# A change to a kernel

A Trainium2 kernel in raw Bass. Each change is traced through the code before it is run; then its result is given, and at the end why.

## The inputs

From the reference program:

~~~python
D_MODEL = 1024
BATCH = 1
SEQ = 1024
DEPTH = 1
DEC_BATCH = 1
DEC_SEQ = 32
PAST_LEN = 512
CHUNK = 64
N_META = 16
Q_BLOCK = 128
META_PAD = Q_BLOCK - N_META
RET_HEADS = 4
RET_QK_DIM = D_MODEL // 8
RET_V_DIM = D_MODEL // 4
RET_QK_W = RET_HEADS * RET_QK_DIM
RET_V_W = RET_HEADS * RET_V_DIM
FOX_HEADS = 8
FOX_DIM = D_MODEL // 8
FOX_W = FOX_HEADS * FOX_DIM
D_FF = 4 * D_MODEL
ROPE_BASE = 10000.0
EPS = 1e-6
NEG_INF = -1e30
IN_SIZES = (RET_QK_W, RET_QK_W, RET_V_W, RET_V_W, FOX_W, FOX_W, FOX_W, FOX_HEADS, D_MODEL, D_MODEL)
IN_W = 2 * RET_QK_W + 2 * RET_V_W + 3 * FOX_W + FOX_HEADS + 2 * D_MODEL
kernel_name = "hybrid_retention_fox_stream_step"
_drawn_inputs = setup_inputs
def setup_inputs(seed: int = 0) -> dict:
    key = jax.random.key(seed)
    ks = jax.random.split(key, 20)
    nrm = jax.random.normal
    x_prompt = nrm(ks[0], (BATCH, SEQ, D_MODEL), jnp.float32)
    x_sample = nrm(ks[1], (DEC_BATCH, DEC_SEQ, D_MODEL), jnp.float32)
    state_ret = 0.3 * nrm(ks[2], (DEPTH, DEC_BATCH, RET_HEADS, RET_QK_DIM, RET_V_DIM), jnp.float32)
    cache_fox_k = nrm(ks[3], (DEPTH, DEC_BATCH, PAST_LEN, FOX_HEADS, FOX_DIM), jnp.float32)
    cache_fox_v = nrm(ks[4], (DEPTH, DEC_BATCH, PAST_LEN, FOX_HEADS, FOX_DIM), jnp.float32)
    b_forget = jnp.linspace(1.0, 5.0, FOX_HEADS, dtype=jnp.float32)[None, :] + 0.1 * nrm(ks[5], (DEPTH, FOX_HEADS), jnp.float32)
    cache_fox_logf = jax.nn.log_sigmoid(
        b_forget[:, None, None, :] + 0.5 * nrm(ks[6], (DEPTH, DEC_BATCH, PAST_LEN, FOX_HEADS), jnp.float32))
    meta_tokens = nrm(ks[7], (N_META, D_MODEL), jnp.float32)
    norm1_g = 1.0 + 0.02 * nrm(ks[8], (DEPTH, D_MODEL), jnp.float32)
    w_in = nrm(ks[9], (DEPTH, D_MODEL, IN_W), jnp.float32) * D_MODEL ** -0.5
    q_norm_g = 1.0 + 0.02 * nrm(ks[10], (DEPTH, FOX_DIM), jnp.float32)
    k_norm_g = 1.0 + 0.02 * nrm(ks[11], (DEPTH, FOX_DIM), jnp.float32)
    ret_gn_g = 1.0 + 0.02 * nrm(ks[12], (DEPTH, RET_V_W), jnp.float32)
    w_ret_out = nrm(ks[13], (DEPTH, RET_V_W, D_MODEL), jnp.float32) * RET_V_W ** -0.5
    w_fox_out = nrm(ks[14], (DEPTH, FOX_W, D_MODEL), jnp.float32) * FOX_W ** -0.5
    w_o = nrm(ks[15], (DEPTH, D_MODEL, D_MODEL), jnp.float32) * D_MODEL ** -0.5
    norm2_g = 1.0 + 0.02 * nrm(ks[16], (DEPTH, D_MODEL), jnp.float32)
    w_ff1 = nrm(ks[17], (DEPTH, D_MODEL, D_FF), jnp.float32) * D_MODEL ** -0.5
    w_ff2 = nrm(ks[18], (DEPTH, D_FF, D_MODEL), jnp.float32) * D_FF ** -0.5
    return {"x_prompt": x_prompt, "x_sample": x_sample, "state_ret": state_ret,
            "cache_fox_k": cache_fox_k, "cache_fox_v": cache_fox_v, "cache_fox_logf": cache_fox_logf,
            "meta_tokens": meta_tokens, "norm1_g": norm1_g, "w_in": w_in, "b_forget": b_forget,
            "q_norm_g": q_norm_g, "k_norm_g": k_norm_g, "ret_gn_g": ret_gn_g,
            "w_ret_out": w_ret_out, "w_fox_out": w_fox_out, "w_o": w_o, "norm2_g": norm2_g,
            "w_ff1": w_ff1, "w_ff2": w_ff2}
def setup_inputs(seed=0):
    import zlib
    import numpy as np
    out = dict(_drawn_inputs(seed))
    spreads = {}
    factors = {'q_norm_g': 186.898, 'ret_gn_g': 22.17, 'norm2_g': 9.279}
    for name, (base, spread) in spreads.items():
        noise = np.random.default_rng([zlib.crc32(name.encode()), seed]).standard_normal(out[name].shape)
        drawn = base * np.exp(spread * noise) if base else spread * noise
        out[name] = __import__('jax').numpy.asarray(drawn.astype(out[name].dtype))
    for name, factor in factors.items():
        out[name] = (out[name] * factor).astype(out[name].dtype)
    return out
~~~

## The kernel

This version passes the check below. Parts that the changes do not touch are left out, as marked.

~~~python
from contextlib import ExitStack
import concourse.bass as bass
from concourse import mybir
F32 = mybir.dt.float32
F32R = mybir.dt.float32r
ALU = mybir.AluOpType
ACT = mybir.ActivationFunctionType
AX = mybir.AxisListType
P = 128
D = 1024
KC = D // P
SEQ = 1024
NT = SEQ // P
NS = 32
NM = 16
NPAST = 512
NC = NPAST // P
TOUT = SEQ + NS
TALL = TOUT + NM
TPAD = (NT + 1) * P
NQ = NT + 1
FH = 8
RH = 4
RV = 256
# ... lines 25 to 28 left out
UNIT = 1024
NB = 2
MB = 6
def hybrid_step(nc, x_prompt, x_sample, state_ret, cache_k, cache_v, cache_logf, meta, norm1_g, w_in,
# ... lines 33 to 36 left out
    def sb(name, shape, dt=F32, stack=ctx):
        return stack.enter_context(nc.sbuf_tensor(name, shape, dt))
    def sem(name):
        return ctx.enter_context(nc.semaphore(name))
# ... lines 41 to 46 left out
    ck = cache_k.rearrange("l b t h d -> (l b t) (h d)")
    cv = cache_v.rearrange("l b t h d -> (l b t) (h d)")
# ... lines 49 to 59 left out
    pk = p_k.rearrange("l b t h d -> (l b t) (h d)")
    pv = p_v.rearrange("l b t h d -> (l b t) (h d)")
    plf = p_logf.rearrange("l b t h -> (l b t) h")
    sk = s_k.rearrange("l b t h d -> (l b t) (h d)")
    sv = s_v.rearrange("l b t h d -> (l b t) (h d)")
# ... lines 65 to 67 left out
    pq = dram("q_rows", (NM + SEQ, D))
    sq = dram("q_rows_sample", (NS, D))
    prv = dram("rv_rows", (NM + SEQ, D))
    srv = dram("rv_rows_sample", (NS, D))
    rot = dram("rotated", (8, P, TALL))
    gates = dram("gates", (3 * KC, P, TOUT))
    negc = dram("neg_cumsum", (FH, SEQ + NM + NPAST + NS))
    foxT = dram("fox_out_T", (KC, P, TOUT))
    retT = dram("ret_out_T", (KC, P, TOUT))
    hrow = dram("h_rows", (TOUT, D))
    xh = sb("act_hi", [P, KC, TPAD], F32R)
    xl = sb("act_lo", [P, KC, TPAD], F32R)
    raw = sb("w_raw", [P, 2, UNIT])
# ... lines 81 to 89 stand in the diff
    lsum = sb("row_sum", [P, 2])
    linv = sb("row_sum_inv", [P, 2])
    bfT = sb("b_forget_col", [FH, 1])
    def arena(sizes):
        with ExitStack() as s:
            return [sb(n, shape, dt, s) for n, shape, dt in sizes]
    xt, xn, g1, xsq = arena([("x_rows", [P, NQ, D], F32), ("xn_rows", [P, 2, D], F32), ("norm1_bc", [P, D], F32), ("x_squares", [P, 2, D], F32)])
    lfc, cosT, sinT, gq, gk, cst, crow, lfr, ncum, _, junk, lf, _, rows = arena([
        ("lf_tmp", [FH, 2, TALL], F32), ("cos", [P, TALL], F32), ("sin", [P, TALL], F32),
        ("gq_bc", [P, P], F32), ("gk_bc", [P, P], F32), ("cumsum", [FH, TALL + NPAST], F32),
# ... lines 100 to 115 stand in the diff
        ("rv_rows_sb", [P, NT, RV], F32), ("rv_rows_m", [NM, RV], F32), ("rv_rows_s", [NS, RV], F32),
        ("y_raw", [P, NQ, RV], F32), ("bn_stats", [P, NQ, 8], F32), ("ret_gate_T", [P, 2, TOUT], F32),
        ("attention_end", [P, 312], F32), ("sample_state", [P, RV], F32), ("rqT", [P, TALL], F32),
        ("rkT", [P, TALL], F32), ("decay", [P, 264], F32)])
    _, _, _, araw0, _, mtmp, _, araw1 = arena([
        ("stage_kept2", [P, 2, TALL], F32), ("merged_T_kept", [P, KC, TOUT], F32), ("ret_state_kept", [P, RV], F32),
        ("ret_out_back0", [P, 3, TOUT], F32), ("x_again_kept", [P, 3008], F32), ("gated", [P, 2, 352], F32),
        ("kept", [P, 1504], F32), ("ret_out_back1", [P, 3, TOUT], F32)])
    hsb, hn, xrow, g2, hsq = arena([("h_sb", [P, NQ, D], F32), ("hn_rows", [P, 2, D], F32),
                               ("x_again", [P, 2, NQ, 256], F32), ("norm2_bc", [P, D], F32), ("h_squares", [P, 2, D], F32)])
    yT, hback, yout, uh, ul, relu, usq = arena([
        ("y_T", [P, KC, TOUT], F32), ("h_back", [P, 2, D], F32), ("y_rows", [P, 2, D], F32),
        ("u_hi", [P, 4, TOUT], F32R), ("u_lo", [P, 4, TOUT], F32R), ("relu", [P, 2, 352], F32), ("u", [P, 2, 352], F32)])
    pt = ctx.enter_context(nc.psum_tensor("ps_turn", [P, 2, 512], F32))
    with ExitStack() as narrow:
        pd = narrow.enter_context(nc.psum_tensor("ps_dense", [P, NB, 512], F32))
        ps = narrow.enter_context(nc.psum_tensor("ps_scores", [P, 3 * 512], F32))
        po = narrow.enter_context(nc.psum_tensor("ps_out", [P, 512], F32))
    pm = ctx.enter_context(nc.psum_tensor("ps_mlp", [P, MB, 512], F32))
    w_in_s = [sem(f"w_landed{i}") for i in range(2)]
    w_hi_s = sem("w_hi_ready")
    w_lo_s = sem("w_lo_ready")
# ... lines 138 to 144 stand in the diff
    a_ssq = sem("ssq_ready")
    a_root = sem("root_ready")
    v_norm = sem("rows_normed")
    t_done = [sem("turned0"), sem("turned1")]
# ... lines 149 to 153 left out
    class At:
        def __init__(self, first, step=0, i=None):
            self.first, self.step, self.i = first, step, i
        def __add__(self, k):
            return At(self.first + k, self.step, self.i)
        def __sub__(self, k):
            return self + (-k)
        def mod(self, m):
            assert self.i is None or self.step % m == 0
            return self.first % m
        def times(self, m, plus=0):
            return At(self.first * m + plus, self.step * m, self.i).v
        @property
        def v(self):
            return self.first if self.i is None else self.i * self.step + self.first
# ... lines 169 to 172 left out
    U_GB, N_GB = U_TURN + 3 * FH, N_TURN + 9 * FH
# ... lines 174 to 183 left out
    ST_GB = ST_TURN + 64 * FH
# ... lines 185 to 187 left out
    def bank(n):
# ... lines 189 to 191 left out
    def load_unit(sp, u, src):
        wait(sp, w_lo_s, (u - 1).v)
        k = src.shape[1]
        sp.dma_start(raw[:, u.mod(2), :].rearrange("p (k m) -> p k m", k=k), src).then_inc(w_in_s[u.mod(2)], 16)
    def split_hi(act, u, n):
        act.wait_ge(w_in_s[u.mod(2)], At(u.first // 2, u.step // 2, u.i).times(16, 16))
# ... lines 198 to 203 left out
    def turned_piece(pe, n, us, c, w, part, hi=xh, lo=xl, kc=KC, m0=0, parts=3):
        if part == 0:
            wait(pe, bank_free, (n - ((MB if in_mlp(n) else NB) - 1)).v)
        width = UNIT // kc
        a, b = (x[:, us, :].rearrange("p (k m) -> p k m", m=width) for x in (wh, wl))
        each = 3 * kc // parts
        for x in range(part * each, (part + 1) * each):
            k = x // 3
            lhs, rhs = ((b, hi), (a, lo), (a, hi))[x % 3]
            mm = nc.tensor.matmul(bank(n)[:, 0:w], lhs[:, k, m0:m0 + P], rhs[:, k, c:c + w],
                                  start=(x == 0), stop=(x == 3 * kc - 1))
        if part == parts - 1:
            mm.then_inc(mm_done, 1)
    def turned_step(pe, n, us, c, w, **kw):
        turned_piece(pe, n, us, c, w, 0, parts=1, **kw)
    def strip_step(pe, n, u, i):
        wait(pe, bank_free, (n - 1).v)
        for k in range(KC):
# ... lines 222 to 224 left out
            for q, (lhs, rhs) in enumerate(((xh, b), (xl, a), (xh, a))):
                mm = nc.tensor.matmul(pd[:, n.mod(NB), 0:256], lhs[:, k, t], rhs,
                                      start=(k == 0 and q == 0), stop=(k == KC - 1 and q == 2))
        mm.then_inc(mm_done, 1)
    def link(dve, ins, chain):
        ins.then_inc(dch, 1)
        chain[0] = chain[0] + 1
        dve.wait_ge(dch, chain[0].v)
    def root_end(dve, w, scale, chain, c0=0):
# ... lines 234 to 236 left out
        link(dve, nc.vector.tensor_tensor(t, e, v, ALU.mult), chain)
        link(dve, nc.vector.tensor_scalar(e, t, -0.5, 1.5, ALU.mult, ALU.add), chain)
        link(dve, nc.vector.scalar_tensor_tensor(o, rr, scale, e, ALU.mult, ALU.mult), chain)
    def turn_rows_pe(pe, rows_ap, i, a_base, norm_base):
        pe.wait_ge(v_norm, norm_base + i + 1)
        for g in range(2):
            wait(pe, a_lo, a_base + max(2 * i + g - 1, 0))
            for c in range(4):
                mm = nc.tensor.transpose(pt[:, g, c * P:c * P + P],
                                         rows_ap[:, i % 2, (4 * g + c) * P:(4 * g + c + 1) * P], ident[:])
            mm.then_inc(t_done[g], 1)
    def resplit_hi(j, src):
        c, w = O3[j]
        for k in range(KC):
            nc.scalar.copy(xh[:, k, c:c + w], src[k][:, c:c + w]).then_inc(a_hi, 1)
    def resplit_lo(dve, j, src, base):
        c, w = O3[j]
        for k in range(KC):
            dve.wait_ge(a_hi, base + KC * j + k + 1)
            nc.vector.tensor_tensor(xl[:, k, c:c + w], src[k][:, c:c + w], xh[:, k, c:c + w], ALU.subtract).then_inc(a_lo, 1)
# ... lines 257 to 267 left out
    def turn_rows_act(act, i, t_base):
        for g in range(2):
            act.wait_ge(t_done[g], t_base[g] + i + 1)
            nc.scalar.copy(act_cols(xh, i, g), pt[:, g, :].rearrange("p (c t) -> p c t", c=4)).then_inc(a_hi, 1)
    def turn_rows_dve(dve, i, h_base):
        for g in range(2):
            dve.wait_ge(a_hi, h_base + 2 * i + g + 1)
            nc.vector.tensor_tensor(act_cols(xl, i, g), pt[:, g, :].rearrange("p (c t) -> p c t", c=4),
                                    act_cols(xh, i, g), ALU.subtract).then_inc(a_lo, 1)
    def att_groups():
        out = []
# ... lines 279 to 285 stand in the diff
        return out
    GROUPS = att_groups()
    PER_BANK = [sum(g[2] == b for g in GROUPS) for b in range(2)]
    T_ATT = [NQ + 1, NQ + 1]
    T_NORM2 = [T_ATT[b] + FH * PER_BANK[b] for b in range(2)]
# ... lines 291 to 295 left out
    NKEY = SEQ + NM
    def turn_prologue(q):
        if q < 2:
            return [(qrow[:, 4 * q + x, :], x * P, P) for x in range(4)], [(qT[:, 512 * q:512 * q + 512], 0, 512)]
        if q < 4:
            z = q - 2
# ... lines 302 to 336 stand in the diff
    D_GQ, D_COL = P, 2 * P
    C_KP, C_KM, C_KS, C_GP, C_GS = range(5)
    RT_GROUPS = [(e, [(e, 4 * z + x, P) for x in range(4)]) for e in range(2) for z in range(2)]
    RT_GROUPS.append((None, [(0, NT, P), (1, NT, P)]))
# ... lines 341 to 346 left out
    stored = sem("stored")
    unit_v = sem("rotated_ready")
    lf_raw = sem("logf_raw")
    lf_e = sem("logf_exp")
# ... lines 351 to 356 stand in the diff
    m_done = sem("max_done")
    e_done = sem("exp_done")
    p_done = sem("probs_ready")
# ... lines 360 to 389 left out
    def _(sp):
        sp.dma_start(ident[:], c_ident).then_inc(const_in, 16)
# ... lines 392 to 396 left out
        sp.dma_start(maskf[:], c_mask).then_inc(const_in, 16)
# ... lines 398 to 405 left out
        sp.dma_start(xt[NS:NS + NM, NT, :], meta).then_inc(x_in[NT], 16)
# ... lines 407 to 412 left out
        strip_units(At(U_STRIP + 2), slice(W_FQ + 256, W_FQ + 512))
        sp.wait_ge(a_lo, A_NORM1)
        for dst, src in ((crow[:], clf.rearrange("(c p) h -> p c h", p=P)), (gq[:], q_norm_g[0].partition_broadcast(P)),
                         (gk[:], k_norm_g[0].partition_broadcast(P)), (cosT[:], c_cos), (sinT[:], c_sin)):
            sp.dma_start(dst, src).then_inc(small_in, 16)
        for s in range(2, 4):
            strip_units(At(U_STRIP + 2 * s), slice(W_FQ + 256 * s, W_FQ + 256 * s + 256))
        for kind in range(1, 4):
            with sp.Fori(0, 2) as i:
                for s in range(2):
# ... lines 423 to 436 stand in the diff
        def turn_unit(h, q):
            load_unit(sp, At(U_TURN + 3 * h.first + q, 3 * h.step, h.i),
# ... lines 439 to 444 stand in the diff
        sp.wait_ge(stored, 12 * ST_STRIP)
        load_v(At(0))
        turn_unit(At(0), 2)
        def next_head(h):
            turn_unit(h + 1, 0)
            turn_unit(h + 1, 1)
            sp.wait_ge(s_done, h.times(9, 1))
# ... lines 452 to 455 left out
        with sp.Fori(0, FH // 2 - 1) as i:
            for b in range(2):
                next_head(At(b, 2, i))
        next_head(At(FH - 2))
# ... lines 460 to 463 left out
        def load_gate(x, kind):
            sp.wait_ge(bank_free, N_FOX + 3 * (x - 1))
            sp.dma_start(stage[:, x % 2, 0:TOUT], gates[3 * (x % 8) + kind]).then_inc(g_in[x % 2], 16)
        def load_ret_qk(r):
            for dst, src in ((rqT[:], rot[r]), (rkT[:], rot[RH + r]), (dec[:], c_decay[r])):
                sp.dma_start(dst, src).then_inc(ld_r, 16)
        def load_ret_v(r):
            c = slice(r * RV, r * RV + RV)
            for dst, src in ((rvrow[:], prv[NM:, c].rearrange("(i p) d -> p i d", p=P)), (rvm[:], prv[0:NM, c]),
                             (rvs[:], srv[:, c])):
                sp.dma_start(dst, src).then_inc(ld_rv, 16)
        def load_ret_gate(r):
            for dst, src in ((s0s[:], st_in[r]), (rgT[:, 0, :], gates[6 * r]), (rgT[:, 1, :], gates[6 * r + 3])):
                sp.dma_start(dst, src).then_inc(ld_s, 16)
# ... lines 478 to 483 left out
        sp.wait_ge(s_done, 9 * (FH - 1) + 1)
# ... lines 485 to 569 left out
    def _(pool):
        nc.gpsimd.memset(xt[:, NT, :], 0.0).then_inc(pad_ok, 1)
        def store_strip(s, prompt, sample, c, normed, n=None):
# ... lines 573 to 576 left out
            src = rows[:, s.mod(2)]
            pool.dma_start(prompt[NM:, c].rearrange("(i p) d -> p i d", p=P), src[:, 0:NT, :]).then_inc(stored, 16)
            pool.wait_ge(stored, s.times(ST_STRIP, 16))
            pool.dma_start(sample[:, c], src[0:NS, NT, :]).then_inc(stored, 16)
            pool.dma_start(prompt[0:NM, c], src[NS:NS + NM, NT, :]).then_inc(stored, 16)
            pool.wait_ge(stored, s.times(ST_STRIP, ST_STRIP))
        def store_logf():
            pool.wait_ge(s_read, 1)
            pool.dma_start(negc, ncum[:]).then_inc(lf_st, 16)
            pool.wait_ge(lf_r, 1)
            pool.dma_start(plf[NM:, :].rearrange("(i p) h -> p i h", p=P), lfr[:, 0:NT, :]).then_inc(lf_st, 16)
            pool.dma_start(slf, lfr[0:NS, NT, :]).then_inc(lf_st, 16)
            pool.dma_start(plf[0:NM, :], lfr[NS:NS + NM, NT, :]).then_inc(lf_st, 16)
# ... lines 590 to 601 left out
        with pool.Fori(0, FH // 2) as i:
            for b in range(2):
                h = At(b, 2, i)
                pool.wait_ge(unit_v, h.times(1, 1))
                pool.dma_start(row_of(rot, h), stage[:, b, :]).then_inc(stored, 16)
                pool.wait_ge(stored, h.times(64, ST_TURN + 16))
                pool.wait_ge(bank_free, h.times(9, N_TURN + 6))
                pool.dma_start(row_of(gates, h, 3, 0), stage[:, 1 - b, 0:TOUT]).then_inc(stored, 16)
                pool.wait_ge(stored, h.times(64, ST_TURN + 32))
                pool.wait_ge(o_read, h.times(9, O0 + 9))
                pool.dma_start(row_of(foxT, h), fst[:]).then_inc(stored, 16)
                pool.wait_ge(stored, h.times(64, ST_TURN + 48))
                pool.wait_ge(bank_free, h.times(9, N_TURN + 9))
                pool.dma_start(row_of(gates, h, 3, 1), stage[:, b, 0:TOUT]).then_inc(stored, 16)
# ... lines 616 to 618 left out
        def ret_head(r, gb):
            def store_gb(q):
                pool.wait_ge(bank_free, r.times(12, N_GB + 3 * q + 3))
                pool.dma_start(row_of(gates, r, 12, 3 * q + 2), stage[:, q % 2, 0:TOUT]).then_inc(stored, 16)
# ... lines 623 to 643 left out
        for s in range(4):
            c = slice(256 * s, 256 * s + 256)
            pool.wait_ge(bank_free, N_WO + NQ * (s + 1))
            pool.dma_start(hrow[0:SEQ, c].rearrange("(i p) d -> p i d", p=P), hsb[:, 0:NT, c]).then_inc(h_st, 16)
            pool.dma_start(hrow[SEQ:, c], hsb[0:NS, NT, c]).then_inc(h_st, 16)
# ... lines 649 to 652 left out
    def _(pe):
# ... lines 654 to 663 left out
        for j, (c, w) in enumerate(T3):
# ... lines 665 to 669 left out
        def logf_turns():
            pe.wait_ge(small_in, 80)
            for c in range(NC):
                mm = nc.tensor.transpose(pt[0:FH, 0, c * P:c * P + P], crow[:, c, :], ident[:])
            mm.then_inc(t_done[0], 1)
            pe.wait_ge(lf_ok, 1)
            for i in range(NQ):
                w = P if i < NT else NS + NM
                mm = nc.tensor.transpose(pt[0:w, 1, FH * i:FH * i + FH], lf[:, i * P:i * P + w], ident[0:FH, 0:FH])
            mm.then_inc(t_done[1], 1)
        for s in range(1, 4):
            strip(At(U_STRIP + 2 * s), At(N_STRIP + NQ * s))
            if s == 1:
                logf_turns()
        for kind in range(1, 4):
# ... lines 685 to 691 stand in the diff
            if j < 0:
                for src, c, n in turn_prologue(blocks)[0]:
# ... lines 694 to 702 stand in the diff
                pe.wait_ge(t_read[b], h.times(PER_BANK[b], T_READ0[b] + sum(x[2] == b for x in GROUPS[:g])))
        def scores(h, j):
            pe.wait_ge(s_read, h.times(9, S0 + j))
            if j == 0:
                turned_before(h, 6)
            if j < NT:
# ... lines 709 to 723 stand in the diff
            for g in step_groups(j)[:2]:
                tgroup(h, g)
        def weigh(h, j):
            gs = step_groups(j)
            for g in gs[2:]:
                tgroup(h, g)
            early = [b for g in gs[:2] for b in GROUPS[g][1]]
            turned_before(h, gs[:2][-1] + 1)
            if j == 0:
                pe.wait_ge(ld_v, h.times(64, 64))
# ... lines 734 to 746 stand in the diff
            c, w = (T3 if x == 0 else O3)[j]
            u = At(U_TURN + 3 * h.first + x, 3 * h.step, h.i)
            if p % 9 == 0:
                pe.wait_ge(w_lo_s, (u + 1).v)
            turned_piece(pe, At(N_TURN + 9 * h.first + p // 3, 9 * h.step, h.i), ring(u), c, w, p % 3)
        for head in range(FH):
# ... lines 753 to 770 left out
        def ret_a(r, c):
            c0, m = CH[c]
            if c:
                pe.wait_ge(r_ad, r.times(NCH, c))
                nc.tensor.matmul(ps[0:m, 0:m], rkT[:, c0:c0 + m], rqT[:, c0:c0 + m], start=True, stop=True)
            nc.tensor.transpose(pt[0:m, 0, 0:P], rkT[:, c0:c0 + m], ident[:]).then_inc(r_a, 1)
        def ret_b(r, c):
            c0, m = CH[c]
# ... lines 779 to 782 left out
            mm = nc.tensor.matmul(ps[:, 1024:1024 + RV], kd[0:m, c % 2, :], v, start=True, stop=True)
            if c == 0:
                mm.then_inc(r_b, 1)
            else:
                st = s0s if c == NCH - 1 else state
                nc.tensor.matmul(ps[0:m, 512:512 + RV], sTd[0:m, c % 2, 0:m], v, start=True, stop=False)
                nc.tensor.matmul(ps[0:m, 512:512 + RV], qg[:, c % 2, 0:m], st[:], start=False, stop=True).then_inc(r_b, 1)
# ... lines 790 to 796 left out
        def ret_head(r, fox):
# ... lines 798 to 812 left out
            for q, (e, tiles) in enumerate(RT_GROUPS):
                if q >= 2:
                    pe.wait_ge(r_tr, r.times(5, q - 1))
                for x, (ee, i, w) in enumerate(tiles):
                    mm = nc.tensor.transpose(pt[:, q % 2, P * x:P * x + w], yraw[0:w, i, ee * P:ee * P + P], ident[0:w, 0:w])
                mm.then_inc(r_t, 1)
# ... lines 819 to 866 left out
        def turn_y(i):
            w = P if i < NT else NS
            pe.wait_ge(bank_free, N_MLP + 7 * G_N + 12 + 8 * (third_of(i) + 1))
            for g in range(2):
                if i:
                    pe.wait_ge(y_rd, 2 * i + g - 1)
                for c in range(4):
                    mm = nc.tensor.transpose(pt[0:w, g, c * P:c * P + P], yT[:, 4 * g + c, i * P:i * P + w], ident[:])
                mm.then_inc(t_done[g], 1)
# ... lines 876 to 890 left out
    def _(act):
        def square1(i):
            act.wait_ge(x_in[i], 16 if i < NT else 32)
            wait(act, a_ssq, i - 1)
            nc.scalar.activation(xsq[:, i % 2, :], xt[:, i, :], ACT.Square, accum_out=stat[:, 0, i:i + 1]).then_inc(a_ssq, 1)
# ... lines 896 to 921 left out
        def log_gates():
            act.wait_ge(lf_raw, 1)
            nc.scalar.activation(lfc[:, 0, :], lfc[:, 1, :], ACT.Exp, scale=-1.0).then_inc(e_done, 1)
            act.wait_ge(e_done, 1)
            nc.scalar.activation(lfc[:, 1, :], lfc[:, 0, :], ACT.Ln, bias=1.0).then_inc(lf_e, 1)
        def logf_rows():
            act.wait_ge(t_done[1], NQ + 1)
            nc.scalar.copy(lfr[:, 0:NT, :], pt[:, 1, 0:NT * FH].rearrange("p (i h) -> p i h", h=FH)).then_inc(t_read[1], 1)
            nc.scalar.copy(lfr[0:NS + NM, NT, :], pt[0:NS + NM, 1, NT * FH:NQ * FH]).then_inc(lf_r, 1)
        def strip(s, root, squares):
            u, n = At(U_STRIP + 2 * s.first, 2 * s.step, s.i), At(N_STRIP + NQ * s.first, NQ * s.step, s.i)
# ... lines 933 to 939 left out
        def head_squares(s, n):
            for i in range(NQ):
                act.wait_ge(bank_free, (n + i + 1).v)
                for e in range(2):
                    ins = nc.scalar.activation(junk[:, 2 * i + e, :], rows[:, s.mod(2), i, e * P:e * P + P], ACT.Square,
                                               accum_out=stat[:, 0, 2 * i + e:2 * i + e + 1])
            ins.then_inc(ssq2, 1)
# ... lines 947 to 954 left out
        strip(At(9), False, False)
        with act.Fori(0, 3) as i:
            for s in range(2):
# ... lines 958 to 966 stand in the diff
                    act.wait_ge(t_done[1], h.times(PER_BANK[1], T_ATT[1] + nth(g) + 1))
                    read_group(lambda o, i_: nc.scalar.copy(o, i_), g).then_inc(t_read[1], 1)
        def turn_split(h, x):
            split_hi(act, At(U_TURN + 3 * h.first + x, 3 * h.step, h.i),
                     At(N_TURN + 9 * h.first + 3 * x - 6, 9 * h.step, h.i))
        with act.Fori(0, FH // 2) as i:
# ... lines 973 to 982 left out
        def open_gate(x, i=None, step=0):
            act.wait_ge(g_in[x % 2], At(16 * (x // 2 + 1), 8 * step, i).v)
            nc.scalar.activation(stage[:, x % 2, 0:TOUT], stage[:, x % 2, 0:TOUT], ACT.Sigmoid).then_inc(g_ok, 1)
        def ret_head(r, fox):
            def split(x):
                split_hi(act, At(U_GB + 4 * r.first + x, 4, r.i), At(N_GB + 12 * r.first + 3 * x - 6, 12, r.i))
# ... lines 989 to 1030 left out
        for i in range(NQ):
            act.wait_ge(bank_free, N_WO + 3 * NQ + i + 1)
            wait(act, a_ssq, NQ + i - 1)
            nc.scalar.activation(hsq[:, i % 2, :], hsb[:, i, :], ACT.Square, accum_out=stat[:, 0, i:i + 1]).then_inc(a_ssq, 1)
# ... lines 1035 to 1041 left out
        def mlp_group(g, tail):
            for q in range(4):
                split_hi(act, At(U_MLP + q + 2, 8, g), At(N_MLP + 3 * q, G_N, g))
                for j, (c, w) in enumerate(O3):
# ... lines 1046 to 1048 left out
                    nc.scalar.activation(relu[:, par, 0:w], bank(n)[:, 0:w], ACT.Relu).then_inc(u_relu, 1)
# ... lines 1050 to 1057 left out
        with act.Fori(0, 7) as g:
            mlp_group(g, False)
        mlp_group(7, True)
    @block.vector
# ... lines 1062 to 1069 stand in the diff
            nc.vector.tensor_scalar(stat[:, 1, c], stat[:, 0, c], 1.0 / D, EPS, ALU.mult, ALU.add).then_inc(ms_ok, 1)
            dve.wait_ge(a_root, b + 1)
            root_end(dve, 3, 1.0, ch, 3 * b)
        def norm_row(i, src, dst, gain, t_base):
            if i >= 2:
                for g in range(2):
                    dve.wait_ge(t_done[g], t_base[g] + i - 1)
            nc.vector.scalar_tensor_tensor(dst[:, i % 2, :], src[:, i, :], stat[:, 5, i:i + 1], gain[:],
                                           ALU.mult, ALU.mult).then_inc(v_norm, 1)
        def forget_read(j):
# ... lines 1080 to 1082 left out
            nc.vector.tensor_scalar(lf[:, c:c + w], pd[0:FH, (N_FF + j) % NB, 0:w], bfT[:, 0:1], None, ALU.add).then_inc(bank_free, 1)
# ... lines 1084 to 1108 left out
        def logf_rest():
            dve.wait_ge(small_in, 80)
            dve.wait_ge(lf_e, 1)
            link(dve, nc.vector.memset(lfc[:, 0, :], 1.0), ch)
# ... lines 1113 to 1115 left out
            dve.wait_ge(t_done[0], NQ + 1)
            nc.vector.tensor_copy(cst[:, NKEY:NKEY + NPAST], pt[0:FH, 0, :]).then_inc(t_read[0], 1)
            dve.wait_ge(t_read[0], 1)
            nc.vector.tensor_tensor_scan(cst[:, 0:NM], one[:, 0:NM], lf[:, TOUT:TALL], 0.0, ALU.mult, ALU.add).then_inc(o_read, 1)
            dve.wait_ge(o_read, 1)
            link(dve, nc.vector.tensor_tensor_scan(cst[:, NM:NKEY], one[:, 0:SEQ], lf[:, 0:SEQ], cst[:, NM - 1:NM], ALU.mult, ALU.add), ch)
            link(dve, nc.vector.tensor_tensor_scan(cst[:, NKEY:NKEY + NPAST], one[:, 0:NPAST], cst[:, NKEY:NKEY + NPAST], 0.0, ALU.mult, ALU.add), ch)
            link(dve, nc.vector.tensor_tensor_scan(cst[:, NKEY + NPAST:], one[:, 0:NS], lf[:, SEQ:TOUT], cst[:, NKEY + NPAST - 1:NKEY + NPAST], ALU.mult, ALU.add), ch)
            nc.vector.tensor_scalar(ncum[:], cst[:], -1.0, None, ALU.mult).then_inc(s_read, 1)
        def strip(s, gain=None, scale=None):
            u, n = At(U_STRIP + 2 * s.first, 2 * s.step, s.i), At(N_STRIP + NQ * s.first, NQ * s.step, s.i)
            for i in range(NQ):
                if i == 0:
                    wait(dve, stored, s.times(ST_STRIP, -ST_STRIP) if s.i is not None or s.first > 1 else 0)
# ... lines 1130 to 1134 left out
                if i == 0:
                    dve.wait_ge(ssq2, s.v)
                    nc.vector.tensor_scalar(stat[:, 1, :], stat[:, 0, :], 1.0 / P, EPS, ALU.mult, ALU.add).then_inc(ssq_v, 1)
                if i == 1:
                    dve.wait_ge(a_root, (s + 3).v)
                    root_end(dve, 18, scale, ch)
                if 1 <= i <= 3:
                    for x in range(3 * i - 3, 3 * i):
                        for e in range(2):
                            r = rows[:, 1 - s.mod(2), x, e * P:e * P + P]
                            ins = nc.vector.scalar_tensor_tensor(r, r, stat[:, 5, 2 * x + e:2 * x + e + 1], gain[:], ALU.mult, ALU.mult)
                if i == 3:
                    ins.then_inc(strip_ok, 1)
        for s in range(1, 5):
# ... lines 1149 to 1154 stand in the diff
            for s in range(2):
                strip(At(5 + s, 2, i), gk, 1.0)
            assert ch[0].first == c0.first + 10
        ch[0] = At(c0.first + 20)
        strip(At(9))
        with dve.Fori(0, 3) as i:
# ... lines 1161 to 1179 stand in the diff
                if GROUPS[g][2] == 0:
                    dve.wait_ge(t_done[0], h.times(PER_BANK[0], T_ATT[0] + nth(g) + 1))
                    read_group(lambda o, i_: nc.vector.tensor_copy(o, i_), g).then_inc(t_read[0], 1)
        def out_read(h, j):
# ... lines 1184 to 1187 left out
            nc.vector.tensor_copy(fst[:, j * P:j * P + w], po[:, 0:w]).then_inc(o_read, 1)
        def turn_split(h, x):
            split_lo(dve, At(U_TURN + 3 * h.first + x, 3 * h.step, h.i))
        def turn_read(h, t):
            x, j = t // 3, t % 3
            c, w = (T3 if x == 0 else O3)[j]
            n = At(N_TURN + 9 * h.first + t, 9 * h.step, h.i)
            slot = (h.first + x) % 2
# ... lines 1196 to 1199 left out
            if x:
                nc.vector.tensor_copy(stage[:, slot, c:c + w], z).then_inc(bank_free, 1)
                return
            tmp = rtmp[:, n.mod(2)]
# ... lines 1204 to 1207 left out
            ins = nc.vector.tensor_tensor(stage[:, slot, c:c + w], tmp[:, 0, 0:w], tmp[:, 1, 0:w], ALU.add)
            if j == 2:
                ins.then_inc(unit_v, 1)
        c0 = ch[0]
# ... lines 1212 to 1218 stand in the diff
                maxes(h, 0)
                turn_read(h, 1)
                for j in range(1, 9):
                    scale_probs(h, j - 1)
# ... lines 1223 to 1228 left out
                    out_read(h, j - 1)
                    if j in (2, 4, 6):
                        turn_split(h, {2: 2, 4: 3, 6: 4}[j])
                scale_probs(h, 8)
# ... lines 1233 to 1239 stand in the diff
            if c >= 2:
                dve.wait_ge(r_b, r.times(NCH, c - 1))
            kcol = D_COL + (C_KM if c == 0 else (C_KS if c == NCH - 1 else C_KP))
            if c:
                nc.vector.tensor_tensor(sTd[0:m, c % 2, 0:m], ps[0:m, 0:m], dec[0:m, 0:m], ALU.mult)
                nc.vector.tensor_tensor(qg[:, c % 2, 0:m], rqT[:, c0_:c0_ + m], dec[:, D_GQ:D_GQ + m], ALU.mult)
            nc.vector.tensor_scalar(kd[0:m, c % 2, :], pt[0:m, 0, 0:P], dec[0:m, kcol:kcol + 1], None, ALU.mult).then_inc(r_ad, 1)
        def ret_bd(r, c):
            c0_, m = CH[c]
            dve.wait_ge(r_b, r.times(NCH, c + 1))
            U = ps[:, 1024:1024 + RV]
# ... lines 1251 to 1254 left out
            nc.vector.tensor_copy(yraw[0:m, i, :], ps[0:m, 512:512 + RV])
            link(dve, nc.vector.bn_stats(bns[0:m, i, 0:6], ps[0:m, 512:512 + RV]), ch)
            st, gcol = (s0s, C_GS) if c == NCH - 1 else (state, C_GP)
            nc.vector.scalar_tensor_tensor(st[:], st[:], dec[:, D_COL + gcol:D_COL + gcol + 1], U, ALU.mult, ALU.add)
            nc.vector.bn_aggr(bns[0:m, i, 6:8], bns[0:m, i, 0:6]).then_inc(r_bd, 1)
            dve.wait_ge(r_bd, r.times(NCH, c + 1))
        def gated(n, gate_count, slot, m, c, w, first):
            dve.wait_ge(g_ok, gate_count)
            dve.wait_ge(mm_done, (n + 1).v)
            z, gt = pd[:, n.mod(NB), 0:w], stage[:, slot, c:c + w]
            if first:
# ... lines 1266 to 1269 left out
            nc.vector.tensor_tensor(m, m, mtmp[:, n.mod(2), 0:w], ALU.add).then_inc(m_ok, 1)
        def ret_head(r, fox):
            def read(t):
                q, (c, w) = t // 3, O3[t % 3]
                n = At(N_GB + 12 * r.first + t, 12, r.i)
# ... lines 1275 to 1281 left out
                nc.vector.tensor_copy(stage[:, q % 2, c:c + w], pd[:, n.mod(NB), 0:w]).then_inc(bank_free, 1)
# ... lines 1283 to 1302 left out
            nc.vector.tensor_scalar(stat[:, 1, 0:NQ], bns[:, :, 7], 1.0, EPS, ALU.mult, ALU.add).then_inc(r_v, 1)
# ... lines 1304 to 1307 left out
            for i in range(NQ):
                m = P if i < NT else NS
                ins = nc.vector.tensor_scalar(yraw[0:m, i, :], yraw[0:m, i, :], bns[0:m, i, 6:7], stat[0:m, 5, i:i + 1],
                                              ALU.subtract, ALU.mult)
            ins.then_inc(r_n, 1)
# ... lines 1313 to 1315 left out
            for q, (e, tiles) in enumerate(RT_GROUPS):
                dve.wait_ge(r_t, r.times(5, q + 1))
                gain = lambda ee: gnT[:, bass.ds(r.times(2, ee), 1)]
                if e is not None:
                    t0 = tiles[0][1] * P
                    ins = nc.vector.scalar_tensor_tensor(rgT[:, e, t0:t0 + 512], pt[:, q % 2, :], gain(e),
                                                         rgT[:, e, t0:t0 + 512], ALU.mult, ALU.mult)
                else:
                    for ee in range(2):
                        ins = nc.vector.scalar_tensor_tensor(rgT[:, ee, SEQ:TOUT], pt[:, q % 2, P * ee:P * ee + NS],
                                                             gain(ee), rgT[:, ee, SEQ:TOUT], ALU.mult, ALU.mult)
                ins.then_inc(r_tr, 1)
# ... lines 1328 to 1351 left out
        def norm2_batch(b):
            dve.wait_ge(a_ssq, NQ + 3 * b + 3)
            c = slice(3 * b, 3 * b + 3)
            nc.vector.tensor_scalar(stat[:, 1, c], stat[:, 0, c], 1.0 / D, EPS, ALU.mult, ALU.add).then_inc(r_v, 1)
# ... lines 1356 to 1361 left out
        for s in range(4):
# ... lines 1363 to 1365 left out
            for i in range(NQ):
# ... lines 1367 to 1375 left out
                nc.vector.tensor_tensor(hsb[0:m, i, 256 * s:256 * s + 256], pd[0:m, n.mod(NB), 0:256],
                                        xrow[0:m, s % 2, i, :], ALU.add).then_inc(bank_free, 1)
# ... lines 1378 to 1390 left out
        def mlp_group(g, tail):
# ... lines 1392 to 1401 left out
            def accumulate(q, m, j, step):
# ... lines 1403 to 1407 left out
                nc.vector.tensor_tensor(y, y, bank(n)[:, 0:w], ALU.add).then_inc(bank_free, 1)
# ... lines 1409 to 1425 left out
        def y_out(i):
# ... lines 1427 to 1430 left out
            for g in range(2):
                dve.wait_ge(t_done[g], T_FIN[g] + i + 1)
                nc.vector.tensor_tensor(yout[0:w, i % 2, 512 * g:512 * g + 512], pt[0:w, g, :],
                                        hback[0:w, i % 2, 512 * g:512 * g + 512], ALU.add).then_inc(y_rd, 1)
# ... lines 1435 to 1445 left out
def shape_constants():
    import numpy as np
    f = np.float32
    ident = np.eye(P, dtype=f)
# ... lines 1450 to 1487 left out
~~~

## The check

Each version is built for the chip and then run in the instruction-level simulator with its race detector on. The run must end, and the outputs must be finite and agree with the reference within bounds. A version can fail by a data race, a semaphore race, a deadlock, NaN or inf, wrong values, a read of memory that it has not written, or a refusal by the build. The simulator fills memory that was never written with NaN and refuses most reads of bytes that still belong to an earlier tile.

## Change 1, to the kernel above

~~~diff
--- before.py
+++ after.py
@@ -81,9 +81,7 @@
     wh = sb("w_hi", [P, 4, UNIT], F32R)
     wl = sb("w_lo", [P, 4, UNIT], F32R)
     ident = sb("ident", [P, P])
-    identr = sb("ident_r", [P, P], F32R)
     maskf = sb("mask", [P, P])
-    maskr = sb("mask_r", [P, P], F32R)
     stat = sb("stat", [P, 8, 18])
     gnT = sb("gn_gain", [P, KC])
     mx = sb("neg_max", [P, 2])
@@ -100,16 +98,16 @@
         ("cache_lf_rows", [P, NC, FH], F32), ("logf_rows", [P, NQ, FH], F32),
         ("neg_cumsum_sb", [FH, SEQ + NM + NPAST + NS], F32), ("norm1_end", [P, 6520], F32),
         ("row_squares", [P, 18, P], F32), ("logf_T", [FH, TALL], F32), ("values_end", [P, 208], F32), ("strip_rows", [P, 2, NQ, 256], F32)])
-    (stage, _, _, prob, qT, pT, kcT, rtmp, kT, qrow, qsrow, krow, kmrow, ksrow, kcrow, ncr, vrow, vmrow, vsrow, vcrow,
-     fst) = arena([
+    (stage, _, _, prob, qT, pT, kcT, rtmp, kT, qrow, mix, krow, kcrow, ncr, vrow, vmrow, vsrow, vcrow,
+     fst, _, ncm) = arena([
         ("stage", [P, 2, TALL], F32), ("cos_kept", [P, TALL], F32), ("sin_kept", [P, TALL], F32),
         ("probs", [P, 2, SEQ + NM], F32), ("fqT", [P, TOUT], F32), ("probsT", [P, NT + 1, P], F32),
         ("fkcT", [P, NPAST], F32), ("rot_tmp", [P, 2, 2, 360], F32), ("fkT", [P, SEQ + NM + NS], F32),
-        ("fq_rows", [P, NT, P], F32), ("fq_rows_s", [NS, P], F32), ("fk_rows", [P, NT, P], F32),
-        ("fk_rows_m", [NM, P], F32), ("fk_rows_s", [NS, P], F32), ("fk_rows_c", [P, NC, P], F32),
-        ("negc_rows", [P, SEQ + NM + NPAST + NS], F32), ("fv_rows", [P, NT, P], F32), ("fv_rows_m", [NM, P], F32), ("fv_rows_s", [NS, P], F32),
+        ("fq_rows", [P, NT, P], F32), ("few_rows", [P, P], F32), ("fk_rows", [P, NT, P], F32),
+        ("fk_rows_c", [P, NC, P], F32),
+        ("negc_rows", [P, SEQ + NM + NPAST + NS], F32), ("fv_rows", [P, NT, P], F32), ("fv_rows_m", [P, P], F32), ("fv_rows_s", [P, P], F32),
         ("fv_rows_c", [P, NC, P], F32),
-        ("fox_stage", [P, TOUT], F32)])
+        ("fox_stage", [P, TOUT], F32), ("ret_loads", [P, 3000], F32), ("negc_masked", [P, TOUT], F32)])
     (_, mT, state, sTd, kd, qg, rvrow, rvm, rvs, yraw, bns, rgT, _, s0s, rqT, rkT, dec) = arena([
         ("stage_kept", [P, 2, TALL], F32), ("merged_T", [P, KC, TOUT], F32), ("ret_state", [P, RV], F32),
         ("scores_T", [P, 2, P], F32), ("k_decayed", [P, 2, P], F32), ("q_decayed", [P, 2, P], F32),
@@ -138,7 +136,6 @@
     mm_done = sem("dense_done")
     bank_free = sem("dense_read")
     const_in = sem("const_landed")
-    const_ok = sem("const_ready")
     pad_ok = sem("pad_zeroed")
     x_in = [sem(f"x_landed{i}") for i in range(NQ)]
     dch = sem("dve_chain")
@@ -279,7 +276,7 @@
         for q in range(6):
             out.append((-1, q, len(out) % 2))
         for j in range(NT):
-            blocks = list(range(j + 1)) + [NT]
+            blocks = [NT] + list(range(j + 1))
             for b in range(0, len(blocks), 4):
                 out.append((j, blocks[b:b + 4], len(out) % 2))
         out.append((NT, list(range(NC + 1)), len(out) % 2))
@@ -302,35 +299,26 @@
             return ([(krow[:, 4 * z + x, :], x * P, P) for x in range(4)],
                     [(kT[:, NM + 512 * z:NM + 512 * z + 512], 0, 512)])
         if q == 4:
-            return ([(kcrow[:, 0, :], 0, P), (qsrow[:], P, NS), (kmrow[:], P + 32, NM), (ksrow[:], P + 64, NS)],
-                    [(kcT[:, 0:P], 0, P), (qT[:, SEQ:TOUT], P, NS), (kT[:, 0:NM], P + 32, NM),
-                     (kT[:, NKEY:NKEY + NS], P + 64, NS)])
+            return ([(kcrow[:, 0, :], 0, P), (mix[:], P, P)],
+                    [(kcT[:, 0:P], 0, P), (qT[:, SEQ:TOUT], P, NS), (kT[:, NKEY:NKEY + NS], P + 32, NS),
+                     (kT[:, 0:NM], P + 64, NM)])
         return [(kcrow[:, x + 1, :], x * P, P) for x in range(3)], [(kcT[:, P:], 0, 3 * P)]
-    def prob_block(j, b):
-        if j == NT:
-            return b * P, (P if b < NC else NS)
-        return (0, NM) if b == NT else (NM + b * P, P)
+    def prob_col(j, b):
+        return b * P if j == NT else (0 if b == NT else NM + b * P)
+    def turned_at(j, b):
+        return b if j == NT else (0 if b == NT else b + 1)
+    S_ROWS = slice(P - NS, P)
+    def att_shape(j):
+        return (slice(0, P), NM + P * (j + 1)) if j < NT else (S_ROWS, NPAST + NS)
     def read_group(eng_copy, g):
         j, blocks, bank = GROUPS[g]
         if j < 0:
             for dst, c, w in turn_prologue(blocks)[1]:
                 last = eng_copy(dst, pt[:, bank, c:c + w])
             return last
-        if j == NT:
-            eng_copy(pT[:, 0, 0:NS], pt[:, bank, 0:NS])
-            eng_copy(pT[:, 1:NC, 0:NS], pt[:, bank, P:P + 3 * NS].rearrange("p (b w) -> p b w", b=3))
-            return eng_copy(pT[0:NS, NC, 0:NS], pt[0:NS, bank, P + 3 * NS:P + 4 * NS])
-        width = P
-        full = [b for b in blocks if prob_block(j, b)[1] == P]
-        if full:
-            n = len(full)
-            last = eng_copy(pT[:, full[0]:full[0] + n, 0:width],
-                            pt[:, bank, 0:n * width].rearrange("p (b w) -> p b w", b=n))
-        for x, b in enumerate(blocks):
-            k = prob_block(j, b)[1]
-            if k != P:
-                last = eng_copy(pT[0:k, b, 0:width], pt[0:k, bank, x * width:x * width + width])
-        return last
+        w = NS if j == NT else P
+        i0, m = turned_at(j, blocks[0]), len(blocks)
+        return eng_copy(pT[:, i0:i0 + m, 0:w], pt[:, bank, 0:m * w].rearrange("p (b w) -> p b w", b=m))
     S0, E0, O0 = 1, 1, 1
     CH = [(TOUT, NM)] + [(i * P, P) for i in range(NT)] + [(SEQ, NS)]
     NCH = len(CH)
@@ -351,6 +339,7 @@
     lf_ok = sem("logf_ready")
     lf_r = sem("logf_rows_ready")
     lf_st = sem("logf_stored")
+    few_ok = sem("few_rows_zero")
     ld_qk = sem("qk_landed"); ld_v = sem("v_landed"); ld_n = sem("negc_landed")
     s_done = sem("scores_done")
     s_read = sem("scores_read")
@@ -423,14 +412,14 @@
                     strip_units(At(U_STRIP + 8 * kind + 2 * s, 4, i), bass.ds(i * 512 + (cols[kind] + 256 * s), 256))
         def load_qk(h):
             hc = bass.ds(h.times(P), P)
-            for dst, src in ((qrow[:], pq[NM:, hc].rearrange("(i p) d -> p i d", p=P)), (qsrow[:], sq[:, hc]),
-                             (krow[:], pk[NM:, hc].rearrange("(i p) d -> p i d", p=P)), (kmrow[:], pk[0:NM, hc]),
-                             (ksrow[:], sk[:, hc]), (kcrow[:], ck[:, hc].rearrange("(i p) d -> p i d", p=P))):
+            for dst, src in ((qrow[:], pq[NM:, hc].rearrange("(i p) d -> p i d", p=P)), (mix[0:NS, :], sq[:, hc]),
+                             (krow[:], pk[NM:, hc].rearrange("(i p) d -> p i d", p=P)), (mix[64:64 + NM, :], pk[0:NM, hc]),
+                             (mix[32:32 + NS, :], sk[:, hc]), (kcrow[:], ck[:, hc].rearrange("(i p) d -> p i d", p=P))):
                 sp.dma_start(dst, src).then_inc(ld_qk, 16)
         def load_v(h):
             hc = bass.ds(h.times(P), P)
-            for dst, src in ((vrow[:], pv[NM:, hc].rearrange("(i p) d -> p i d", p=P)), (vmrow[:], pv[0:NM, hc]),
-                             (vsrow[:], sv[:, hc]), (vcrow[:], cv[:, hc].rearrange("(i p) d -> p i d", p=P))):
+            for dst, src in ((vrow[:], pv[NM:, hc].rearrange("(i p) d -> p i d", p=P)), (vmrow[0:NM, :], pv[0:NM, hc]),
+                             (vsrow[0:NS, :], sv[:, hc]), (vcrow[:], cv[:, hc].rearrange("(i p) d -> p i d", p=P))):
                 sp.dma_start(dst, src).then_inc(ld_v, 16)
             row = negc[bass.ds(h.v, 1), :].rearrange("a n -> (a n)")
             sp.dma_start(ncr[:], row.partition_broadcast(P)).then_inc(ld_n, 16)
@@ -439,6 +428,7 @@
                       win[:, :, bass.ds(h.times(P, (W_RQ, W_RG, W_GA)[q]), P)])
         sp.wait_ge(stored, 8 * ST_STRIP)
         sp.wait_ge(lf_st, 64)
+        sp.wait_ge(few_ok, 1)
         load_qk(At(0))
         turn_unit(At(0), 0)
         turn_unit(At(0), 1)
@@ -685,7 +675,6 @@
             for s in range(4):
                 strip(At(U_STRIP + 8 * kind + 2 * s), At(N_STRIP + NQ * (4 * kind + s)))
         T_READ0 = (1, 1)
-        pe.wait_ge(const_ok, 1)
         def tgroup(h, g):
             j, blocks, bank = GROUPS[g]
             pe.wait_ge(t_read[bank], h.times(PER_BANK[bank], T_READ0[bank] + nth(g)))
@@ -694,9 +683,11 @@
                     mm = nc.tensor.transpose(pt[:, bank, c:c + n], src, ident[0:n, 0:n])
             else:
                 for x, b in enumerate(blocks):
-                    c, k = prob_block(j, b)
-                    m, o = (NS, P + (x - 1) * NS) if j == NT and x else (P, x * P)
-                    mm = nc.tensor.transpose(pt[0:k, bank, o:o + m], prob[0:m, j % 2, c:c + k], ident[0:m, 0:m])
+                    p = prob[:, j % 2, prob_col(j, b):prob_col(j, b) + P]
+                    if j == NT:
+                        mm = nc.tensor.matmul(pt[:, bank, x * NS:x * NS + NS], p, ident[:, S_ROWS], start=True, stop=True)
+                    else:
+                        mm = nc.tensor.transpose(pt[:, bank, x * P:x * P + P], p, ident[:])
             mm.then_inc(t_done[bank], 1)
         def turned_before(h, g):
             for b in range(2):
@@ -709,15 +700,11 @@
                 n = NM + P * (j + 1)
                 for a in range(0, n, 512):
                     b = min(n, a + 512)
-                    d0 = max(a, n - P)
-                    mm = nc.tensor.matmul(ps[:, a:b], qT[:, j * P:j * P + P], kT[:, a:b], start=True, stop=(d0 >= b))
-                    if d0 < b:
-                        mm = nc.tensor.matmul(ps[:, d0:b], identr[:], maskr[:, d0 - n + P:b - n + P], start=False, stop=True)
+                    mm = nc.tensor.matmul(ps[:, a:b], qT[:, j * P:j * P + P], kT[:, a:b], start=True, stop=True)
             else:
-                q = qT[:, SEQ:TOUT]
-                nc.tensor.matmul(ps[0:NS, 0:512], q, kcT[:], start=True, stop=True)
-                nc.tensor.matmul(ps[0:NS, 512:512 + NS], q, kT[:, NKEY:NKEY + NS], start=True, stop=False)
-                mm = nc.tensor.matmul(ps[0:NS, 512:512 + NS], ident[:, 0:NS], maskr[:, 0:NS].bitcast(F32), start=False, stop=True)
+                q = qT[:, TOUT - P:TOUT]
+                nc.tensor.matmul(ps[:, 0:512], q, kcT[:], start=True, stop=True)
+                mm = nc.tensor.matmul(ps[:, 512:512 + NS], q, kT[:, NKEY:NKEY + NS], start=True, stop=True)
             mm.then_inc(s_done, 1)
         def turn_probs(h, j):
             pe.wait_ge(p_done, h.times(9, j + 1))
@@ -734,13 +721,13 @@
             pe.wait_ge(o_read, h.times(9, O0 + j))
             w = NS if j == NT else P
             if j == NT:
-                parts = [(b, vcrow[:, b, :], pT[:, b, 0:w]) for b in range(NC)] + [(NC, vsrow[:], pT[0:NS, NC, 0:w])]
+                parts = [(b, vcrow[:, b, :]) for b in range(NC)] + [(NC, vsrow[:])]
             else:
-                parts = [(b, vrow[:, b, :], pT[:, b, 0:w]) for b in range(j + 1)] + [(NT, vmrow[:], pT[0:NM, NT, 0:w])]
-            for x, (b, v, p) in enumerate(parts):
+                parts = [(NT, vmrow[:])] + [(b, vrow[:, b, :]) for b in range(j + 1)]
+            for x, (b, v) in enumerate(parts):
                 if b not in early and parts[x - 1][0] in early:
                     turned_before(h, gs[-1] + 1)
-                mm = nc.tensor.matmul(po[:, 0:w], v, p, start=(x == 0), stop=(x == len(parts) - 1))
+                mm = nc.tensor.matmul(po[:, 0:w], v, pT[:, turned_at(j, b), 0:w], start=(x == 0), stop=(x == len(parts) - 1))
             mm.then_inc(o_done, 1)
         def piece(h, p):
             x, j = p // 9, p // 3 % 3
@@ -958,9 +945,9 @@
                 strip(At(10 + s, 2, i), False, False)
         def exps(h, j):
             act.wait_ge(m_done, h.times(9, j + 1))
-            m, n = (P, NM + P * (j + 1)) if j < NT else (NS, NPAST + NS)
-            nc.scalar.activation(prob[0:m, j % 2, 0:n], prob[0:m, j % 2, 0:n], ACT.Exp, bias=mx[0:m, j % 2:j % 2 + 1],
-                                 accum_out=lsum[0:m, j % 2:j % 2 + 1]).then_inc(e_done, 1)
+            m, n = att_shape(j)
+            nc.scalar.activation(prob[m, j % 2, 0:n], prob[m, j % 2, 0:n], ACT.Exp, bias=mx[m, j % 2:j % 2 + 1],
+                                 accum_out=lsum[m, j % 2:j % 2 + 1]).then_inc(e_done, 1)
         def reads(h, gs):
             for g in gs:
                 if GROUPS[g][2] == 1:
@@ -1062,8 +1049,6 @@
     def _(dve):
         ch = [At(0)]
         dve.wait_ge(const_in, 48)
-        nc.vector.tensor_copy(identr[:], ident[:])
-        nc.vector.tensor_copy(maskr[:], maskf[:]).then_inc(const_ok, 1)
         def norm1_batch(b):
             dve.wait_ge(a_ssq, 3 * b + 3)
             c = slice(3 * b, 3 * b + 3)
@@ -1149,6 +1134,12 @@
             strip(At(s), gq, SCALE)
             if s == 1:
                 logf_rest()
+            if s == 2:
+                dve.wait_ge(t_done[1], NQ + 1)
+                dve.wait_ge(a_ssq, NQ)
+                for tile in (mix, vmrow, vsrow):
+                    ins = nc.vector.memset(tile[:], 0.0)
+                ins.then_inc(few_ok, 1)
         c0 = ch[0]
         with dve.Fori(0, 2) as i:
             ch[0] = At(c0.first, 10, i)
@@ -1161,19 +1152,27 @@
             for s in range(2):
                 strip(At(10 + s, 2, i))
         def maxes(h, j):
-            dve.wait_ge(s_done, h.times(9, j + 1))
-            m, n = (P, NM + P * (j + 1)) if j < NT else (NS, NPAST + NS)
+            m, n = att_shape(j)
             if j == 0:
                 dve.wait_ge(ld_n, h.times(16, 16))
-            z, k0 = prob[0:m, j % 2, 0:n], (NKEY if j == NT else 0)
-            nc.vector.tensor_tensor(z, ps[0:m, 0:n], ncr[0:m, k0:k0 + n], ALU.add).then_inc(s_read, 1)
+                blocks = [P, NT, P]
+                nc.vector.tensor_tensor(ncm[:, 0:SEQ].rearrange("p (b w) -> p b w", w=P),
+                                        ncr[:, NM:NKEY].rearrange("p (b w) -> p b w", w=P),
+                                        maskf[:].unsqueeze(1).to_broadcast(blocks), ALU.add)
+                link(dve, nc.vector.tensor_tensor(ncm[S_ROWS, SEQ:TOUT], ncr[S_ROWS, NKEY + NPAST:], maskf[S_ROWS, S_ROWS],
+                                                  ALU.add), ch)
+            dve.wait_ge(s_done, h.times(9, j + 1))
+            z = prob[m, j % 2, 0:n]
+            k0, d, c = (0, n - P, P * j) if j < NT else (NKEY, NPAST, SEQ)
+            nc.vector.tensor_tensor(z[:, 0:d], ps[m, 0:d], ncr[m, k0:k0 + d], ALU.add)
+            nc.vector.tensor_tensor(z[:, d:n], ps[m, d:n], ncm[m, c:c + n - d], ALU.add).then_inc(s_read, 1)
             dve.wait_ge(s_read, h.times(9, S0 + j + 1))
-            nc.vector.tensor_reduce(mx[0:m, j % 2:j % 2 + 1], z, AX.X, ALU.max, negate=True).then_inc(m_done, 1)
+            nc.vector.tensor_reduce(mx[m, j % 2:j % 2 + 1], z, AX.X, ALU.max, negate=True).then_inc(m_done, 1)
         def scale_probs(h, j):
             dve.wait_ge(e_done, h.times(9, E0 + j + 1))
-            m, n = (P, NM + P * (j + 1)) if j < NT else (NS, NPAST + NS)
-            link(dve, nc.vector.reciprocal(linv[0:m, j % 2:j % 2 + 1], lsum[0:m, j % 2:j % 2 + 1]), ch)
-            nc.vector.tensor_scalar(prob[0:m, j % 2, 0:n], prob[0:m, j % 2, 0:n], linv[0:m, j % 2:j % 2 + 1], None,
+            m, n = att_shape(j)
+            link(dve, nc.vector.reciprocal(linv[m, j % 2:j % 2 + 1], lsum[m, j % 2:j % 2 + 1]), ch)
+            nc.vector.tensor_scalar(prob[m, j % 2, 0:n], prob[m, j % 2, 0:n], linv[m, j % 2:j % 2 + 1], None,
                                     ALU.mult).then_inc(p_done, 1)
         def reads(h, gs):
             for g in gs:
@@ -1212,7 +1211,7 @@
         with dve.Fori(0, FH // 2) as i:
             for b in range(2):
                 h = At(b, 2, i)
-                ch[0] = At(c0.first + 9 * b, 18, i)
+                ch[0] = At(c0.first + 10 * b, 20, i)
                 reads(h, range(3))
                 turn_read(h, 0)
                 reads(h, range(3, 6))
@@ -1233,7 +1232,7 @@
                 reads(h, step_groups(8))
                 turn_read(h, 8)
                 out_read(h, 8)
-        ch[0] = At(c0.first + 9 * FH)
+        ch[0] = At(c0.first + 10 * FH)
         def ret_ad(r, c):
             c0_, m = CH[c]
             dve.wait_ge(r_a, r.times(NCH, c + 1))
~~~

### Trace

1. Hunks in order.
 - `identr`, `maskr`, `const_ok`, their two copies and the PE wait go.
 - The attention arena is relaid: `mix` replaces `qsrow`, `kmrow`, `ksrow`; `vmrow`, `vsrow` become 128 partitions; `ret_loads` (padding) and `ncm` are appended.
 - Turn groups put block NT first. Group 4 turns `mix` whole. `prob_col`, `turned_at`, `S_ROWS`, `att_shape` replace `prob_block`; `read_group` is one copy.
 - `few_ok` is added with three memsets after strip 2 and an SP wait. `load_qk` and `load_v` target row slices.
 - PE: probability turns, scores without mask matmuls, sample on partitions 96..127, `weigh` with K=128.
 - ACT and DVE use `att_shape`; `maxes` builds `ncm`; the `dch` count per head goes 9 to 10.

2. Unpacking: 21 names on the left, 21 tiles in the list. Offsets in floats: stage 0, prob 4288, qT 6368, pT 7424, kcT 8576, rtmp 9088, kT 10528, qrow 11600, mix 12624, krow 12752, kcrow 13776, ncr 14288, vrow 15872, vmrow 16896, vsrow 17024, vcrow 17152, fst 17664, padding 18720, ncm 21720 to 22776.

3. Space. The strip arena ends at 17920 + 4608 = 22528, the largest before. The new end is 248 floats more, 992 B. `identr` and `maskr` free 2 × 512 = 1024 B. Net 32 B less per partition, so the allocation does not grow.

4. What do the memsets overwrite? `mix` 12624..12752 lies in `xsq` (12288..14336) of the norm1 arena, and in `norm1_end` padding (7816..14336) of the strip arena. `dve.wait_ge(a_ssq, NQ)` requires all nine squares, the only printed writers of `xsq`. `vmrow` and `vsrow`, 16896..17152, lie in `lf` (16640..17712). Its PE readers end with `mm.then_inc(t_done[1], 1)`: nine row turns plus this one make 10 = NQ + 1, the value waited for. The DVE scans of `lf` ran in `logf_rest` at s == 1, and the last ones are linked. Both overlaps are covered.

5. Can that wait hang? PE issues `logf_turns` after strip 1 and before strip 2, while DVE reaches the memsets after reading strip 2. The tenth `t_done[1]` therefore precedes the data DVE has already consumed. The inc sits on the third memset; VectorE is a strict FIFO in the Trainium skill (TensorE page), and nothing reads the tiles before `few_ok`. SP waits on it before `load_qk(At(0))`, hence also before `load_v`.

6. Early loads: `load_qk` covers 11600..14288 while strips 8 to 11 still use `rows` from 17920; no contact. `ncr`, `vrow` and the rest land after `stored, 12 * ST_STRIP`. `ncm` overlaps `rows` (to 22528) but is first written after `ld_n`, which follows that wait.

7. Retention arena: s0s 18976, rqT 19232, rkT 20304, dec 21376 to 21640. These can load early; fst ends at 18720 and ncm begins at 21720, so neither meets them. rvrow to rvs is 11616..14176, inside the q/k rows, and ncr starts at 14288. SP's printed wait `s_done, 9 * (FH - 1) + 1` puts the last head's prologue turns behind it. rgT (16552..18664) overlaps value rows and fst as it did before; its waits are in left-out lines.

8. Prologue group 4: `mix` rows 0..31 are sample q, 32..63 sample k, 64..79 meta k, 80..127 zero. The transpose puts them at columns 128, 160, 192, matching `P`, `P + 32`, `P + 64`. Six DMAs still feed `ld_qk`, four feed `ld_v`.

9. Do wider probability blocks read unwritten data? Block NT takes columns 0..127 for every j; j=0 writes n = 144. Block b=7 ends at 16 + 1024 = 1040, the width. pT[0] rows 16..127 then hold real probabilities, multiplied by `vmrow` rows 16..127, zeroed and never loaded. For j=8, slot 0, block 4 takes columns 512..639; sample writes only to 544 on rows 96..127. The remainder was written by j=6, n = 912, on all partitions: finite. The matmul against `ident[:, S_ROWS]` gives out[k, s] = prob[96+s, k]; stale key rows 32..127 meet `vsrow` zeros.

10. `read_group`: j=7 groups are [NT,0,1,2], [3..6], [7], at pT 0..3, 4..7, 8, contiguous. j=0 is [NT,0]. j=8 copies 5 × 32 columns, all written on 128 partitions. In `weigh(h, 7)` the third group writes pT[8] while early matmuls read 0..7; the wait fires at b=7, since 6 is early and 7 is not. PSUM: each turn has its own start and stop on disjoint columns; `start` clears bits, not data (PSUM page of the Trainium skill), and nothing there accumulates.

11. Sample scores: qT columns 928..1055 put sample queries on output partitions 96..127, and only those are read. Could the next head overwrite qT 928..1023 while this runs? DVE's next `reads` come after `out_read(h, 8)`. ACT copies need `t_done` from prologue turns whose PE position is in left-out lines; group 4 also writes qT's tail, already read by the old j=8 scores.

12. Mask: j=0 gives d = 16, c = 0; j=3 gives n = 528, d = 400, c = 384; j=7 gives d = 912, c = 896. ncm[128j + k] = ncr[16 + 128j + k] + mask[q, k], as needed. Sample: ncr 1552..1584, 32 columns, with mask[96:, 96:], the same triangle as [0:32, 0:32] if it is causal, as its former use shows. Both SBUF inputs start at partition 96, and the PSUM adds have one PSUM input each. The broadcast view has partition first and a zero middle step.

13. Ordering in `maxes`: the first ncm write is followed by a linked second one in the same queue, so the wait covers both. The two z writes end in `s_read`, waited for before the reduce. Moving `ld_n` ahead of `s_done` leaves both in the same DVE slot, with only producers of `ncm` between.

14. Chain: one link in `maxes(h, 0)` plus nine in `scale_probs` is 10; `10 * b`, step 20, and `10 * FH` agree.

15. Removed PE wait: it guarded `identr` and `maskr`, which no printed line reads now. `ident` reaches PE through `v_norm`, which DVE issues after `const_in, 48`; DVE reads `maskf` behind the same wait.

16. No fault follows from the printed lines. The riskiest access is the memset of `vmrow`/`vsrow` over `lf`, closed by `dve.wait_ge(t_done[1], NQ + 1)`; next the stale j=8 columns, closed by the zeroed `vsrow`. The forecast is a pass.

Verdict before the run: it passes the check (chance of passing: 86 in 100).

### Result

The version failed with a data race.

~~~text
RaceCondition: Single-core race (core 0)
WRITE(negc_masked) without proper synchronization with prior op READ(strip_rows) that updates stored to 752, but this WRITE only waited on stored >= 736. The prior op is SDMA packets on SWDGE queue 0 (qPoolDynamic) engines 0,1,2,3,4,5,6,7,8,9,10,11,12,13,14,15 (#50 on engine 0).
Prior Instruction I-835 :  PL DMACopy out=[dt.float32@rv_rows_sample_set:R[Pool_tmp_833][[1024, 32], [1, 256]], R64[Pool_bcreg1_lo:Pool_bcreg1_hi]] in=[dt.float32@strip_rows_set+4352:[[4608, 32], [1, 256]], R64[Pool_bcreg1_lo:Pool_bcreg1_hi]] queue=qPoolDynamic mode=Copy oob_is_err=True cce_op=AluOpType.bypass single_packet=False ant_dge_precooked=False  update:S[stored]+=16
Current Instruction I-18590 : DVE TensorTensor wait:S[negc_landed]>=R[DVE_tmp_18587] out=[dt.float32@negc_masked_set:[[1056, 128], [1, 1024]]] in=[dt.float32@negc_rows_set+16:[[1584, 128], [1, 1024]], dt.float32@mask_set:[[128, 128], [0, 8], [1, 128]]] op=AluOpType.add 
~~~

## Trying a fix

The WRITE is the first addition into `ncm` (`negc_masked`, floats 21720 to 22776); the READ is Pool's second store of strip 15, from `rows[0:NS, NT, :]` of slot 1 (`strip_rows`, slot at 20224 to 22528). Each strip adds three times 16, so strip 15 starts at 720 and its stores reach 736, 752 and 768. The write counts only 736, likely from a left-out wait in `turn_read`. The `ld_n` wait follows SP's `12 * ST_STRIP`, 576, which covers strips 0 to 11 alone. Appending `negc_masked` behind `ret_loads` set this off. DVE must see all sixteen strips stored. Waiting for `16 * ST_STRIP` before its head loop covers the second and third store once; moving the tile would cost space. No other printed place needs it: `fst` meets only slot 0, complete at 720.

~~~diff
--- before.py
+++ after.py
@@ -1209,4 +1209,5 @@
                 ins.then_inc(unit_v, 1)
         c0 = ch[0]
+        dve.wait_ge(stored, 16 * ST_STRIP)
         with dve.Fori(0, FH // 2) as i:
             for b in range(2):
~~~

The wait for 768 puts every strip store before the first `ncm` write. Strip 15's stores need only work that DVE has finished by then, so no cycle is expected. Pool itself waits for 768 before the head stores, so later increments come after the counted ones. No space or `dch` count changes. A second fault in the attention code, such as the unseen order around `qT`, remains the main risk, but a pass is likely. Chance of passing: 85 in 100.

The patched version passed the check.

The run confirms that the wait closes the race and that the check finds no second fault behind it; the patched version was not run on a chip. The patch cures the fault. It orders slightly more than the fault asks for: head 0's prologue reads and `turn_read(h, 0)` now also wait for strip 15's stores, which only `ncm` requires. The source of 736, and the forecast's account of what strip 15's stores need, rest on left-out lines.

## Why change 1 failed

A compute engine's write over bytes that a DMA reads must be ordered after that DMA's completion: a wait for a count that can be reached only once this DMA has completed (another DMA in flight on the same semaphore can fill a lower one), in the writer or in an engine that it is ordered after, gives that order. A smaller count on the same semaphore does not give that order. The race detector applies this rule here. Before the change the attention arena ended with `fst` at 18976, short of slot 1. A chip could be harmed too: the Trainium skill's DMA page lets only the full completion count show that a transfer has finished, so the store could send masked sums (not run).

The trace in hindsight. Step 6 went wrong. It noted that "`ncm` overlaps `rows` (to 22528)" and closed this with "first written after `ld_n`, which follows that wait", assuming without counting strips that all use of `rows` was then over.

The printed loops give 16 strips: PE runs strips 1 to 3 after the first, then `for kind in range(1, 4)` with four each, and DVE runs `strip(At(10 + s, 2, i))` up to 15. The same step had spoken only of strips 8 to 11 as still running after the earlier wait for 8, which already left out strips 12 to 15.

Step 3's byte total was right but answered only whether the tile fits. Step 16 therefore ranked two closed accesses as the riskiest and left out the one that raced. Its sentence "No fault follows from the printed lines" and its forecast of a pass were false: no printed wait before the `ncm` write counts the last two stores of strip 15.

To carry over. When a change puts a new tile over bytes of an earlier arena, list every access to those bytes that may still be running, DMA reads and the last trip included, and check that the first write is ordered after each of them. For a DMA, a wait for a count that can be reached only once it has completed, other DMAs in flight on the same semaphore included, not just an earlier multiple, in the writer or in an engine that the writer is ordered after, gives that order.
